# A change to a kernel

A Trainium2 kernel in Tile. Each change is traced through the code before it is run; then its result is given, and at the end why.

## The inputs

From the reference program:

~~~python
D_MODEL = 1024
BATCH = 1
SEQ = 256
DEPTH = 2
HEAD_DIM = 64
GDN_WIDTH = 3 * D_MODEL // 8
CONV_WIDTH = D_MODEL // 4
FOX_WIDTH = D_MODEL - GDN_WIDTH - CONV_WIDTH
MIX_WIDTH = GDN_WIDTH + CONV_WIDTH + FOX_WIDTH
GDN_HEADS = GDN_WIDTH // HEAD_DIM
FOX_HEADS = FOX_WIDTH // HEAD_DIM
GDN_SHORT_CONV = 4
GDN_CHUNK = 64
CONV_KERNEL = 31
FOX_BLOCK = 128
FFN_DENSE = ((8 * D_MODEL // 3 + 127) // 128) * 128
N_EXPERTS = 8
TOP_K = 2
FFN_EXPERT = 7 * D_MODEL // 2
MOE_BLOCK = 128
N_DENSE = (DEPTH + 1) // 2
N_MOE = DEPTH // 2
DEEPNORM_ALPHA = (2 * DEPTH) ** 0.25
DEEPNORM_BETA = (8 * DEPTH) ** -0.25
LN_EPS = 1e-5
NORM_EPS = 1e-6
IN_SIZES = (GDN_WIDTH, GDN_WIDTH, GDN_WIDTH, GDN_HEADS, GDN_HEADS, GDN_WIDTH,
            2 * CONV_WIDTH,
            FOX_WIDTH, FOX_WIDTH, FOX_WIDTH, FOX_HEADS)
IN_COLS = sum(IN_SIZES)
GRID_W = 64
CTX_LEN = 256
N_MIXERS = 4
Q_BLOCK = 128
ROPE_BASE = 10000.0
EPS = 1e-6
NEG_INF = -1e30
GQA_HEADS = 16
GQA_KV_HEADS = 4
def setup_inputs(seed=0):
    out = dict(first_inputs(seed))
    for name, value in second_inputs(seed + 1).items():
        if name != "x":
            out[name + "_2"] = value
    return out
def setup_inputs(seed=0):
    import zlib
    import numpy as np
    out = dict(_drawn_inputs(seed))
    spreads = {}
    factors = {'mix_scale': 3.266,
     'gdn_norm_w': 4.116,
     'cnv_dw_b': 5.077,
     'cnv_ln_g': 4.997,
     'cnv_ln_b': 8.0,
     'norm1_g_2': 8.0,
     'norm2_g_2': 6.481,
     'ffn_conv_b_2': 7.099,
     'gqa_q_norm_g_2': 8.0,
     'gqa_k_norm_g_2': 8.0,
     'mla_q_norm_g_2': 8.0,
     'mla_kv_norm_g_2': 8.0,
     'final_norm_g_2': 2.787}
    for name, (base, spread) in spreads.items():
        noise = np.random.default_rng([zlib.crc32(name.encode()), seed]).standard_normal(out[name].shape)
        drawn = base * np.exp(spread * noise) if base else spread * noise
        out[name] = jnp.asarray(drawn.astype(out[name].dtype))
    for name, factor in factors.items():
        out[name] = (out[name] * factor).astype(out[name].dtype)
    return out
~~~

## The kernel

This version passes the check below. Parts that the changes do not touch are left out, as marked.

~~~python
import math
from contextlib import ExitStack
import numpy as np
import concourse.bass as bass
import concourse.tile as tile
from concourse import mybir
F32 = mybir.dt.float32
R = mybir.dt.float32r
U32 = mybir.dt.uint32
AF = mybir.ActivationFunctionType
OP = mybir.AluOpType
AX = mybir.AxisListType
PSUM = bass.MemoryType.PSUM
D = 1024
T = 256
NK = 8
GH = 6
ALPHA = 4.0 ** 0.25
NF = 2816
FB = NF // 128
UP = 2 * NF
FE = 3584
NEG = -1e30
RB, WB = 5, 5
# ... lines 25 to 31 stand in the diff
PV = 112
QKD = 96
GSWAP = np.arange(64).reshape(2, 2, 16)[:, ::-1, :].reshape(64)
def rope_tables(rot):
    t = np.arange(T)
    row = (t // 64).astype(np.float32)
    col = (t % 64).astype(np.float32)
    half = rot // 2
    inv = (np.float32(10000.0) ** (-np.arange(0, half, 2, dtype=np.float32) / np.float32(half))).astype(np.float32)
    ar, ac = row[:, None] * inv, col[:, None] * inv
    ang = np.concatenate([ar, ar, ac, ac], -1)
    q = rot // 4
    sign = np.tile(np.repeat(np.array([-1.0, 1.0], np.float32), q), 2)
    return np.cos(ang), np.sin(ang) * sign
class Cols:
    def __init__(self):
        self.at = {}
        self.n = 0
        self.parts = []
    def add(self, name, a):
        a = np.asarray(a, np.float32)
        a = a.reshape(a.shape[0], -1)
        if a.shape[0] < 128:
            a = np.concatenate([a, np.zeros((128 - a.shape[0], a.shape[1]), np.float32)])
        self.at[name] = (self.n, a.shape[1])
        self.n += a.shape[1]
        self.parts.append(a)
    def array(self):
        return np.ascontiguousarray(np.concatenate(self.parts, 1))
def shape_constants():
    c = Cols()
    i = np.arange(128)
    same = (i[:, None] // 64) == (i[None, :] // 64)
    c.add("tri", i[:, None] <= i[None, :])
    c.add("trib", (i[:, None] <= i[None, :]) & same)
    c.add("onesb", same)
    c.add("ones", np.ones((128, 128)))
    c.add("bign", np.where((i[:, None] > i[None, :]) & same, 0.0, -NEG))
    c.add("bigt", np.where((i[:, None] <= i[None, :]) & same, 0.0, NEG))
    s = np.zeros((128, 6, 12))
    b = np.zeros((12, 6, 128))
    for j in range(6):
        for p in range(128):
            s[p, j, 2 * j + p // 64] = 1.0
            b[2 * j + p // 64, j, p] = 0.125 if j < 3 else 1.0
    c.add("sels", s)
    c.add("selb", b)
    masks = []
    for m in (1, 2, 4, 8, 16, 32):
        low = (i[:, None] // (2 * m) == i[None, :] // (2 * m)) & (i[:, None] % (2 * m) >= m) & (i[None, :] % (2 * m) < m)
        masks += [low, low.T]
    c.masks = np.ascontiguousarray(np.concatenate(masks, 1).astype(np.float32))
# ... lines 84 to 104 left out
def pack(inp):
    g = {k: np.asarray(v) for k, v in inp.items()}
    A = {}
# ... lines 108 to 125 left out
        for n, src in (("dwb", "cnv_dw_b"), ("lng", "cnv_ln_g"), ("lnb", "cnv_ln_b"), ("mix", "mix_scale")):
# ... lines 127 to 140 left out
        for n, src in (("dtb", "gdn_dt_bias"), ("fb", "fox_f_bias"), ("alog", "gdn_a_log"), ("nw", "gdn_norm_w")):
# ... lines 142 to 152 left out
        A[n] = g[n]
# ... lines 154 to 167 left out
    A["gqaout"] = pack_natural(g["gqa_w_out_2"][0], 2, 512)
# ... lines 169 to 174 left out
class Net:
    def __init__(self, tc, A, cat, pat, rat, es):
        self.tc, self.nc, self.A = tc, tc.nc, A
# ... lines 178 to 180 left out
        self.cp = pool("const", 1)
        self.raw = pool("raw", RB)
        self.wp = pool("wsplit", WB)
        self.xp = pool("xnat", 1)
        self.sp = pool("small", 4)
        self.ps = pool("mm", 6, space=PSUM)
        self.tp = pool("tp", 2, space=PSUM)
        self.C = self.V = self.Rw = self.M = None
        self.ident = self.cp.tile([128, 128], F32, name="ident")
        nc.sync.dma_start(self.ident, A["ident"])
        self.mh = self.cp.tile([128, 32], F32, name="mh")
        nc.vector.memset(self.mh, -0.5)
        self.one = self.cp.tile([128, 1], F32, name="one")
        nc.vector.memset(self.one, 1.0)
        self.side = iter(())
    def load_vectors(self):
        if self.V is None:
            for n, src in (("V", self.A["pv"]), ("Rw", self.A["rows"].partition_broadcast(128))):
                t = self.cp.tile([128, src.shape[-1]], F32, name=n)
                self.nc.sync.dma_start(t, src)
                setattr(self, n, t)
    def load_tables(self):
        if self.C is None:
            self.C = self.bp.tile([128, self.A["consts"].shape[1]], F32, name="C")
            self.nc.sync.dma_start(self.C, self.A["consts"])
    def load_masks(self):
        if self.M is None:
            self.M = self.bp.tile([128, 1536], mybir.dt.uint8, name="M")
            for o in (0, 1024):
                n = min(1024, 1536 - o)
                raw = self.raw.tile([128, 1024], F32, tag="raw", name="raw")
                self.nc.sync.dma_start(raw[:, :n], self.A["masks"][:, o:o + n])
                self.nc.vector.tensor_copy(self.M[:, o:o + n], raw[:, :n])
    def c(self, name, rows=128):
        o, n = self.cat[name]
        return self.C[:rows, o:o + n]
    def tab(self, name):
        o, n = self.cat[name]
        return self.T2[:, o:o + n]
    def v(self, name):
        o, n = self.pat[name]
        return self.V[:, o:o + n]
    def r(self, name):
        o, n = self.rat[name]
        return self.Rw[:, o:o + n]
    def bank(self, name="mm"):
        return self.ps.tile([128, 512], F32, tag="mm", name=name)
    def tbank(self, name="tp"):
        return self.tp.tile([128, 512], F32, tag="tp", name=name)
    def small(self, n, tag, bufs=None):
        return self.sp.tile([128, n], F32, tag=tag, name=tag, bufs=bufs)
    def unit(self, src, n, parts=1):
# ... lines 233 to 238 stand in the diff
        nc.vector.tensor_tensor(lo[:, :n], raw[:, :n], hi[:, :n].bitcast(F32), OP.subtract)
        return hi, lo
    def split(self, hi, lo, src):
        self.nc.scalar.activation(hi, src, AF.Copy)
        self.nc.vector.tensor_tensor(lo, src, hi.bitcast(F32), OP.subtract)
    def mm3(self, out, lh, ll, rh, rl, start, stop):
        mm = self.nc.tensor.matmul
        mm(out, lh, rh, start=start, stop=False)
        mm(out, lh, rl, start=False, stop=False)
        mm(out, ll, rh, start=False, stop=stop)
    def pow_m_half(self, t, n):
        self.nc.gpsimd.tensor_tensor(t, t, self.mh[:t.shape[0], :n], OP.pow)
    def transposed(self, x, tag):
        xT = [self.xt.tile([128, NK, T], R, tag=tag + n, name=tag + n) for n in "hl"]
        self.transposed_into(x, xT, 0)
        return xT
    def row(self, src):
        t = self.raw.tile([128, 1024], F32, tag="raw", name="row")
        self.nc.sync.dma_start(t, src.partition_broadcast(128))
        return t
    def layer_norm(self, y, kind, l, out=None):
        nc = self.nc
        g, b = self.row(self.A[f"ln_{kind}_g"][l:l + 1, :]), self.row(self.A[f"ln_{kind}_b"][l:l + 1, :])
        for t in range(2):
            st = self.sp.tile([128, 2, 6], F32, tag="bnst", name="bnst")
            for h in range(2):
                nc.vector.bn_stats(st[:, h, :], y[:, t, h * 512:(h + 1) * 512])
            mv = self.small(2, "bnmv")
            nc.vector.bn_aggr(mv, st.rearrange("p a b -> p (a b)"))
            rs = self.small(1, "bnrs")
            nc.vector.tensor_scalar(rs, mv[:, 1:2], 1e-5, None, OP.add)
            self.pow_m_half(rs, 1)
            nc.vector.scalar_tensor_tensor(y[:, t, :], y[:, t, :], mv[:, 0:1], g, OP.subtract, OP.mult)
            nc.vector.scalar_tensor_tensor((y if out is None else out)[:, t, :], y[:, t, :], rs, b, OP.mult, OP.add)
    def down_steps(self, lhs, src, order, fin):
        hi, lo = lhs
        acc = [[self.bank() for _ in range(2)] for _ in range(2)]
        for k in order:
            wh, wl = self.unit(src[k], 1024)
            for t in range(2):
                for h in range(2):
                    w = slice(h * 512, h * 512 + 512)
                    tk = slice(t * 128, t * 128 + 128)
                    self.mm3(acc[t][h], hi[:, k, tk], lo[:, k, tk], wh[:, w], wl[:, w], k == order[0], k == order[-1])
                    yield
        for t in range(2):
            for h in range(2):
                fin(t, h, acc[t][h])
    def down(self, lhs, src, fin):
        for _ in self.down_steps(lhs, src, range(lhs[0].shape[1]), fin):
            pass
    def mixer(self, l, x, xT):
        nc, tc = self.nc, self.tc
        mm = nc.tensor.matmul
        with ExitStack() as es:
# ... lines 294 to 342 left out
            def proj(jb):
                wh, wl = self.unit(wit[jb], 1024)
                ps = self.bank()[:, :T]
                for k in range(NK):
                    w = slice(k * 128, k * 128 + 128)
                    self.mm3(ps, wh[:, w], wl[:, w], xh[:, k, :], xl[:, k, :], k == 0, k == NK - 1)
# ... lines 349 to 374 left out
            def proj_natural(n, wsrc, dst):
                acc = [self.bank() for _ in range(2)]
                for kk in range(4):
                    wh, wl = self.unit(self.A[wsrc][kk], 2 * n)
                    for j in range(2):
                        k = 2 * kk + j
                        for t in range(2):
                            tk = slice(t * 128, t * 128 + 128)
                            self.mm3(acc[t][:, :n], xh[:, k, tk], xl[:, k, tk], wh[:, j * n:j * n + n],
                                     wl[:, j * n:j * n + n], k == 0, k == NK - 1)
# ... lines 385 to 635 left out
            for step in ORDER.split():
                name, _, arg = step.partition(":")
# ... lines 638 to 666 left out
            def beside(n):
                for _ in range(n):
                    next(out)
# ... lines 670 to 683 left out
            for c in range(4):
# ... lines 685 to 687 left out
                if c > 0:
# ... lines 689 to 692 left out
                    beside(1)
# ... lines 694 to 715 left out
                beside(1)
# ... lines 717 to 722 left out
            beside(2)
            conv_out(0)
            beside(3)
# ... lines 726 to 731 left out
    def residual(self, x):
        def fin(t, h, acc):
            xs = x[:, t, h * 512:h * 512 + 512]
            self.nc.vector.scalar_tensor_tensor(xs, xs, ALPHA, acc, OP.mult, OP.add)
        return fin
    def ffn(self, x, xT):
# ... lines 738 to 740 left out
        with ExitStack() as es:
# ... lines 742 to 746 left out
            def down(fb, hi, lo):
                wh, wl = self.unit(self.A["ffn2"][fb], 1024)
                for t in range(2):
                    for h in range(2):
                        self.mm3(acc[t][h], hi[:, t * 128:t * 128 + 128], lo[:, t * 128:t * 128 + 128],
                                 wh[:, h * 512:h * 512 + 512], wl[:, h * 512:h * 512 + 512], fb == 0, fb == FB - 1)
            for fb in range(FB):
                b = self.bank("ab")
                for j, n in enumerate(("ffn1", "ffn3")):
                    wh, wl = self.unit(self.A[n][fb], 1024)
                    for k in range(NK):
                        w = slice(k * 128, k * 128 + 128)
                        self.mm3(b[:, j * T:j * T + T], wh[:, w], wl[:, w], xh[:, k, :], xl[:, k, :], k == 0, k == NK - 1)
# ... lines 760 to 772 left out
            fin = self.residual(x)
            for t in range(2):
                for h in range(2):
                    fin(t, h, acc[t][h])
        self.layer_norm(x, "ffn", 0)
    def moe_unit(self, base, u):
        return self.unit(self.A["moe"][bass.ds(base + u * 128, 128), :], 1024)
    def dense_expert(self, p, base, gate, xT, ysum):
        nc = self.nc
        xh, xl = xT
        for g in range(7):
            sa = p.tile([128, 2, 512], F32, tag="dsa", name="dsa", bufs=1)
            for j in range(2):
                ab = [self.bank("dab") for _ in range(2)]
                for u in range(4):
                    wh, wl = self.moe_unit(base, g * 12 + j * 4 + u)
                    for kk in range(2):
                        k = 2 * u + kk
                        for t in range(2):
                            tk = slice(t * 128, t * 128 + 128)
                            self.mm3(ab[t], xh[:, k, tk], xl[:, k, tk], wh[:, kk * 512:kk * 512 + 512],
                                     wl[:, kk * 512:kk * 512 + 512], k == 0, k == NK - 1)
                    if u < 3:
                        yield
# ... lines 797 to 801 left out
                yield
# ... lines 803 to 811 left out
            for h in range(2):
                hs = slice(h * 512, h * 512 + 512)
                yb = [self.bank("dy") for _ in range(2)]
                for f in range(0, 4, 2):
                    wh, wl = self.unit(w2[:, f:f + 2, hs], 1024, 2)
                    for kk in range(2):
                        for t in range(2):
                            tk = slice(t * 128, t * 128 + 128)
                            self.mm3(yb[t], hi[:, f + kk, tk], lo[:, f + kk, tk], wh[:, kk * 512:kk * 512 + 512],
                                     wl[:, kk * 512:kk * 512 + 512], f + kk == 0, f + kk == 3)
                    if f == 0:
                        yield
                for t in range(2):
                    nc.vector.scalar_tensor_tensor(ysum[:, t, hs], yb[t], gate[t], ysum[:, t, hs], OP.mult, OP.add)
                yield
    def moe(self, x, keep):
# ... lines 828 to 830 left out
        right = lambda es, name, bufs=1: es.enter_context(tc.tile_pool(name=name, bufs=bufs, side="right"))
        with ExitStack() as es, ExitStack() as er:
            p1 = es.enter_context(tc.tile_pool(name="moer", bufs=1))
            tail = self.tail(2)
            self.xt = right(er, "xtm")
# ... lines 836 to 844 left out
            next(tail)
# ... lines 846 to 919 left out
            pg = right(er, "moegx")
            gx = [pg.tile([128, NK, T], R, name=f"gx{v}") for v in range(2)]
            dp = right(er, "moed")
            dense = self.dense_expert(dp, base[0], [gsel[:, t, 0:1] for t in range(2)], xT, ysum)
            with tc.tile_pool(name="moeg", bufs=1) as p:
                xnh = p.tile([128, 2, D], R, name="xnh")
                xnl = p.tile([128, 2, D], R, name="xnl")
                self.split(xnh, xnl, x)
                Pa = p.tile([128, 2, 2, 128], R, name="Pa")
                Ps = p.tile([128, 2, 5, 128], R, name="Ps")
                slot = lambda q, t: Pa[:, t, q - 1, :] if q < 3 else Ps[:, t, q - 3, :]
                for q in range(1, 8):
                    for t in range(2):
                        nc.vector.tensor_scalar(slot(q, t), self.c("iota" if q < 3 else "iota64"), pos[:, t, q:q + 1], None, OP.is_equal)
                next(dense)
                for k in range(NK):
                    b = self.bank("gx")
                    for v, src in enumerate((xnh, xnl)):
                        for t in range(2):
                            mm(b[:, v * T:v * T + T], src[:, t, k * 128:k * 128 + 128], Pa[:, t, :, :], start=t == 0, stop=t == 1)
                    nc.scalar.activation(gx[0][:, k, :], b[:, :T], AF.Copy)
                    nc.vector.tensor_copy(gx[1][:, k, :], b[:, T:])
                next(dense)
                for k in range(NK):
                    for v, src in enumerate((xnh, xnl)):
                        b = self.bank("gx")
                        for t in range(2):
                            mm(b[:, :320], src[:, t, k * 128:k * 128 + 128], Ps[:, t, :, :64], start=t == 0, stop=t == 1)
                        (nc.vector.tensor_copy if v else nc.scalar.copy)(gxs[:, k, :, 64 * v:64 * v + 64],
                                                                         b[:, :320].rearrange("p (a b) -> p a b", a=5))
                next(dense)
                gb = self.tbank()
                for q in range(1, 8):
                    for t in range(2):
                        mm(gb[:, q:q + 1], slot(q, t).bitcast(F32), gsel[:, t, q:q + 1], start=t == 0, stop=t == 1)
                nc.vector.tensor_copy(gslot[:, 1:], gb[:, 1:8])
                for q in range(1, 8, 2):
                    n = min(2, 8 - q)
                    b = self.tbank()
                    for j in range(n):
                        for t in range(2):
                            nc.tensor.transpose(b[:, j * T + t * 128:j * T + t * 128 + 128], slot(q + j, t).bitcast(F32), ident)
                    nc.scalar.activation(PT[:, q - 1:q - 1 + n, :], b[:, :n * T].rearrange("p (a b) -> p a b", a=n), AF.Copy)
            em = es.enter_context(ExitStack())
            p = em.enter_context(tc.tile_pool(name="moe", bufs=2))
            credit = 0.0
            rest = None
            def sparse_unit(q, u):
                nonlocal credit, rest
                credit += BESIDE[q > 2]
                while credit > 0:
                    if rest is None:
                        credit -= BESIDE[2]
                        if next(dense, 0) == 0:
# ... lines 974 to 982 stand in the diff
                s = slice((q - 1) * 128, q * 128)
                def product(out, k, lh, w, ws, start, stop):
                    if q < 3:
                        self.mm3(out, lh[0], lh[1], w[0][:, ws], w[1][:, ws], start, stop)
                    else:
                        mm(out, lh, w[0][:, ws], start=start, stop=False)
                        mm(out, lh, w[1][:, ws], start=False, stop=stop)
                def down(g, h):
                    for f in range(4):
                        w = sparse_unit(q, g * 12 + 8 + f)
                        lh = (h[0][:, f, :], h[1][:, f, :]) if q < 3 else h[:, f, :]
                        for z in range(2):
                            product(yb[z], f, lh, w, slice(z * 512, z * 512 + 512), g + f == 0, g == 6 and f == 3)
                def up(g):
                    sa = p.tile([128, 2, 512], F32, tag="esa", name="esa")
                    for j in range(2):
                        ab = self.bank("ab")
                        for u in range(4):
                            w = sparse_unit(q, g * 12 + j * 4 + u)
                            for kk in range(2):
                                k = 2 * u + kk
                                lh = (gx[0][:, k, s], gx[1][:, k, s]) if q < 3 else gxs[:, k, q - 3, :]
                                product(ab, k, lh, w, slice(kk * 512, kk * 512 + 512), k == 0, k == NK - 1)
                        if q >= 3:
                            nc.scalar.activation(sa[:, j, :], ab, AF.Copy)
                        elif j == 0:
                            nc.scalar.activation(sa[:, 0, :], ab, AF.Silu)
                        else:
                            nc.vector.tensor_tensor(sa[:, 0, :], sa[:, 0, :], ab, OP.mult)
                    return sa
                def turn(sa):
                    tb = self.tbank()
                    if q < 3:
                        for f in range(4):
                            nc.tensor.transpose(tb[:, f * 128:f * 128 + 128], sa[:, 0, f * 128:f * 128 + 128], ident)
                        hi = p.tile([128, 4, 128], R, tag="ehi", name="ehi")
                        lo = p.tile([128, 4, 128], R, tag="elo", name="elo")
                        self.split(hi, lo, tb.rearrange("p (a b) -> p a b", a=4))
                        return hi, lo
                    for j in range(2):
                        for f in range(4):
                            o = (4 * j + f) * 64
                            mm(tb[:, o:o + 64], sa[:, j, f * 128:f * 128 + 128], self.c("fold"), start=True, stop=True)
                    hf = p.tile([128, 4, 64], F32, tag="ehf", name="ehf")
                    tv = tb.rearrange("p (j f s) -> p j f s", j=2, f=4)
                    nc.scalar.activation(hf, tv[:, 0], AF.Silu)
                    nc.vector.tensor_tensor(hf, hf, tv[:, 1], OP.mult)
                    hl = p.tile([128, 4, 128], R, tag="ehi", name="ehl")
                    self.split(hl[:, :, :64], hl[:, :, 64:], hf)
                    return hl
                last = None
                for g in range(7):
                    sa = up(g)
                    if last is not None:
                        down(g - 1, turn(last))
                    last = sa
                    if g == 3 and q < 7:
                        base.append(load_base(q + 1))
                down(6, turn(last))
                yh = p.tile([128, D], R, tag="yh", name="yh", bufs=1)
                yl = p.tile([128, D], R, tag="yl", name="yl", bufs=1)
                for h in range(2):
                    hs = slice(h * 512, h * 512 + 512)
                    nc.scalar.activation(yh[:, hs], yb[h], AF.Copy, scale=gslot[:, q:q + 1])
                    nc.vector.scalar_tensor_tensor(yl[:, hs], yb[h], gslot[:, q:q + 1], yh[:, hs].bitcast(F32), OP.mult, OP.subtract)
                for t in range(2):
                    for h in range(2):
                        hs = slice(h * 512, h * 512 + 512)
                        b = self.tbank()
                        tk = slice(t * 128, t * 128 + 128)
                        mm(b, PT[:, q - 1, tk], yh[:, hs], start=True, stop=False)
                        mm(b, PT[:, q - 1, tk], yl[:, hs], start=False, stop=True)
                        nc.vector.tensor_tensor(ysum[:, t, hs], ysum[:, t, hs], b, OP.add)
            for q in range(1, 8):
                expert(q)
# ... lines 1058 to 1063 stand in the diff
                    with tc.If(over[q - 1] > 0), ExitStack() as eo:
                        self.xt = right(eo, "xto")
                        for _ in self.dense_expert(right(eo, "moeo"), base[q], [gov[:, t, q:q + 1] for t in range(2)],
                                                   self.transposed(x, "x"), ysum):
                            pass
            self.layer_norm(ysum, "ffn", 1, x)
    def context_project(self, pool, nat, va):
        nc = self.nc
        ctx = pool.tile([128, 2, D], F32, name="ctxin", bufs=1)
        nc.sync.dma_start(ctx, self.A["ctx"].rearrange("(t p) d -> p t d", p=128))
        hT = pool.tile([128, NK, T], F32, name="ctxT", bufs=1)
        yield
        yield from self.modulated_steps(pool, [ctx[:, 0, :], ctx[:, 1, :]], (hT,), 0, 0, 0, "cc")
        for q in (2, 0, 1):
            acc = [self.bank("cq") for _ in range(2)]
            for u in range(4):
                raw = self.raw.tile([128, 1024], F32, tag="raw", name="raw")
                nc.sync.dma_start(raw, self.A["gqain"][4 * q + u])
                for j in range(2):
# ... lines 1083 to 1089 stand in the diff
        kv = right(keep, "ctxkv")
        self.ctx_out = kv.tile([128, 2, D], F32, name="ctxo")
        va = kv.tile([128, 2, 256], F32, name="gva")
        keys = self.gqa_keys(kv)
        self.ctx_kv = keys, va
        with ExitStack() as es:
            nat = self.gqa_tiles(right(es, "ctxn"))
            with ExitStack() as ep:
                yield from self.context_project(right(ep, "ctxp", 2), nat, va)
            pool = right(es, "ctxa", 2)
            yield from self.key_steps(pool, nat, 0, keys)
            for a in (0, 8):
                yield from self.query_steps(pool, nat, 0, a)
            yield from self.context_attend(pool, nat, keys, va, self.ctx_out)
    def natural(self, *a, **k):
        for _ in self.natural_steps(*a, **k):
            pass
    def natural_steps(self, hT, src, n, groups, emit, tiles=(0, 1), nk=NK, kk=2):
        hi, lo = hT
        step = (n + 511) // 512
        w = n // step
        for q in range(groups):
            acc = {t: [self.bank() for _ in range(step)] for t in tiles}
            for u in range(nk // kk):
                wh, wl = self.unit(src[q * (nk // kk) + u], kk * n)
                for j in range(kk):
                    k = kk * u + j
                    for t in tiles:
                        tk = slice(t * 128, t * 128 + 128)
                        for z in range(step):
                            ws = slice(j * n + z * w, j * n + z * w + w)
                            self.mm3(acc[t][z][:, :w], hi[:, k, tk], lo[:, k, tk], wh[:, ws], wl[:, ws], k == 0, k == nk - 1)
                if u == nk // kk - 1:
                    for t in tiles:
                        for z in range(step):
                            emit(q * step + z, t, acc[t][z][:, :w])
                yield
    def natural_tiles(self, hT, ws, n, emit, tiles):
        hi, lo = hT
        for t in tiles:
            acc = self.bank()[:, :n]
            for k in range(NK):
                tk = slice(t * 128, t * 128 + 128)
# ... lines 1133 to 1144 stand in the diff
                        tk = slice(t * 128, t * 128 + 128)
                        self.mm3(acc[t], hi[:, k, tk], lo[:, k, tk], wh[:, kk * 512:kk * 512 + 512], wl[:, kk * 512:kk * 512 + 512],
                                 k == 0, k == NK - 1)
                    if k < NK - 1:
                        yield
            for t in tiles:
                fin(t, h, acc[t])
            yield
    def ada(self, todo):
        nc = self.nc
        done = None
        cols = {}
        def columns(l, sec, h, acc):
            b = self.tbank()
            for i, v in enumerate(acc):
                for k in range(4):
                    nc.tensor.matmul(b[:, 4 * i + k:4 * i + k + 1], acc[v][:, k * 128:k * 128 + 128], self.one, start=True, stop=True)
            for i, v in enumerate(acc):
                if h == 0:
                    cols[l, sec, v] = self.cp.tile([128, NK], F32, name=f"ada{l}{sec}{v}")
                self.ada_column(l, sec, h, cols[l, sec, v], b[:, 4 * i:4 * i + 4])
                if h:
                    self.mod[l, sec, v] = cols[l, sec, v]
        for l, sec, vecs in todo:
            for h in range(2):
                acc = {v: self.adap.tile([128, 512], F32, tag="acc" + v, name="acc" + v) for v in vecs}
                for u in range(4):
                    raw = self.ada_unit(l, sec, u, h)
                    for j in range(2):
                        for v in vecs:
                            r = raw[:, j * 512:j * 512 + 512]
                            s = self.silu[v][:, 2 * u + j:2 * u + j + 1]
                            if u + j == 0:
                                nc.vector.tensor_scalar(acc[v], r, s, None, OP.mult)
                            else:
                                nc.vector.scalar_tensor_tensor(acc[v], r, s, acc[v], OP.mult, OP.add)
                            yield
                    if u == 2 and done is not None:
                        columns(*done)
                        done = None
                done = (l, sec, h, acc)
        columns(*done)
    def column(self, *key):
        while key not in self.mod:
            next(self.side)
        return self.mod[key]
    def fill(self, n):
        for _ in range(n):
            if next(self.side, 0) == 0:
                self.side = iter(())
                return
# ... lines 1196 to 1206 left out
    def ada_products(self, l, sec):
# ... lines 1208 to 1210 left out
        def finish(h):
            row = self.raw.tile([128, 1024], F32, tag="raw", name="arow")[:2, :512]
            nc.scalar.activation(row, acc[h], AF.Copy)
            yield
# ... lines 1215 to 1220 left out
        for h in range(2):
            acc[h] = self.bank("ada")[:2, :]
            for u in range(4):
                raw = self.ada_unit(l, sec, u, h)
                for j in range(2):
                    nc.tensor.matmul(acc[h], self.silus2[:, 2 * u + j, :], raw[:, j * 512:j * 512 + 512], start=u + j == 0, stop=u + j == 4)
                yield
        last = [finish(h) for h in range(2)]
        next(last[0])
        next(last[1])
        yield
        for f in last:
            next(f, None)
            yield
        for v in cols:
            self.mod[l, sec, v] = cols[v]
    def ada_unit(self, l, sec, u, h):
        raw = self.raw.tile([128, 1024], F32, tag="raw", name="raw")
        self.nc.sync.dma_start(raw.rearrange("p (k d) -> p k d", k=2),
                               self.A[f"ada{l}"][sec, 2 * u:2 * u + 2, :, h * 512:h * 512 + 512].rearrange("k p d -> p k d"))
        return raw
# ... lines 1242 to 1244 left out
        at = sec * NK + 4 * h
# ... lines 1246 to 1251 left out
    def adas(self, todo):
        with self.tc.tile_pool(name="ada", bufs=2) as self.adap:
# ... lines 1254 to 1275 left out
        nc.scalar.activation(sq, src, AF.Square, accum_out=ss)
# ... lines 1277 to 1282 left out
    def modulated_steps(self, pool, xs, hT, at, l, which, v):
# ... lines 1284 to 1292 left out
        for k in range(0, NK, 2):
# ... lines 1294 to 1303 left out
            yield
# ... lines 1305 to 1345 left out
    def query_steps(self, pool, nat, s, a):
        for t in range(2):
            self.head_norm(pool, nat[t], t, s, a, a + 8)
            yield
# ... lines 1350 to 1357 left out
    def key_steps(self, pool, nat, s, keys):
        nc = self.nc
        kh, kl = keys
        for t in range(2):
            self.head_norm(pool, nat[t], t, s, 16, 20)
            yield
        for _ in range(4):
            yield
# ... lines 1366 to 1377 left out
        yield
    def attend(self, pool, oT, at, heads, logits, value, nb, beside, prepare, copies):
# ... lines 1380 to 1416 left out
            on = pool.tile([128, 2, 512], F32, tag="on", name="on", bufs=1)
# ... lines 1418 to 1428 left out
        for i in range(-2, heads + 1):
            for step, h in ((prepare, i + 2), (score, i + 1), (mix, i - 1), (turn, i)):
                if 0 <= h < heads:
                    r = step(h)
                    if step is prepare:
                        pre[h] = r
            if i >= 0:
                next(beside, None)
# ... lines 1437 to 1449 left out
    def gqa_attend(self, pool, oT, at, nat, keys, values, beside):
# ... lines 1451 to 1464 left out
        self.attend(pool, oT, at, 16, logits, lambda h, kb: values[kb // 2][:, kb % 2, (h // 4) * 64:(h // 4) * 64 + 64], 4, beside,
                    prepare, (nc.scalar.copy, nc.scalar.copy))
    def context_attend(self, pool, nat, kv, va, out):
# ... lines 1468 to 1508 left out
        for i in range(-2, 17):
            for step, h in ((prepare, i + 2), (score, i + 1), (mix, i - 1), (turn, i)):
                if 0 <= h < 16:
                    step(h)
                    yield
# ... lines 1514 to 1520 left out
    def up_products(self, l, fb, hT, cols, ws, out):
        for j in range(2):
            wh, wl = ws[j]
            for k in range(NK):
                w = slice(k * 128, k * 128 + 128)
                self.mm3(out[j], wh[:, w], wl[:, w], hT[0][:, k, cols], hT[1][:, k, cols], k == 0, k == NK - 1)
    def up_weights(self, l, fb):
        return [self.unit(self.A[f"up{l}"][fb + FB * j], 1024) for j in range(2)]
# ... lines 1529 to 1543 left out
        hi = pool.tile([128, n], R, tag="chi", name="chi", bufs=8 if streams > 1 else 4)
# ... lines 1545 to 1547 left out
    def conv_ffn_pair(self, pool, S, hT, mod_last):
# ... lines 1549 to 1562 left out
        def down(gi, h):
# ... lines 1564 to 1566 left out
            for f in range(g[0], g[-1], 2):
                wh, wl = self.unit(self.A["dn0"][f:f + 2, :, hs].rearrange("f p d -> p f d"), 1024, 2)
                for j in range(2):
                    hi, lo = H[f + j]
                    for t in range(4):
                        tk = slice(t * 128, t * 128 + 128)
                        self.mm3(acc[t], hi[:, tk], lo[:, tk], wh[:, j * 512:j * 512 + 512], wl[:, j * 512:j * 512 + 512],
# ... lines 1574 to 1589 left out
        ws = [self.unit(self.A["dn0"][f], 1024) for f in groups[-1]]
        for t in range(4):
            tk = slice(t * 128, t * 128 + 128)
            for h in range(2):
                hs = slice(h * 512, h * 512 + 512)
                acc = self.bank("acc")
                for f, (wh, wl) in zip(groups[-1], ws):
                    self.mm3(acc, H[f][0][:, tk], H[f][1][:, tk], wh[:, hs], wl[:, hs], f == groups[-1][0], f == groups[-1][-1])
# ... lines 1598 to 1601 left out
    def conv_ffn_last(self, pool, S, hT):
        acc = [[self.bank("acc") for _ in range(2)] for _ in range(2)]
        pend = []
        def down(fb, hi, lo):
            wh, wl = self.unit(self.A["dn1"][fb], 1024)
            for t in range(2):
                for h in range(2):
                    self.mm3(acc[t][h], hi[:, t * 128:t * 128 + 128], lo[:, t * 128:t * 128 + 128],
                             wh[:, h * 512:h * 512 + 512], wl[:, h * 512:h * 512 + 512], fb == 0, fb == FB - 1)
        for fb in range(FB):
            b = self.bank("ab")
            ps = [b[:, :T], b[:, T:]]
            self.up_products(1, fb, hT, slice(0, T), self.up_weights(1, fb), ps)
            pend.append((fb, *self.glu(pool, 1, fb, ps, 1)))
            if len(pend) > 2:
                down(*pend.pop(0))
        row = self.gate_row(pool, self.column(1, 5, "c"))
        ws = [self.unit(self.A["dn1"][fb], 1024) for fb, _, _ in pend]
        for t in range(2):
            tk = slice(t * 128, t * 128 + 128)
            for h in range(2):
                hs = slice(h * 512, h * 512 + 512)
                for (fb, hi, lo), (wh, wl) in zip(pend, ws):
                    self.mm3(acc[t][h], hi[:, tk], lo[:, tk], wh[:, hs], wl[:, hs], False, fb == FB - 1)
                self.gate_add(pool, row, S[t], h, acc[t][h])
    def lora(self, pool, nat, n, gcol, hT):
        nc = self.nc
        hi, lo = hT
        for t, a in enumerate(nat):
            rs = self.rms_rows(pool, a, n, "lsq")
            nc.vector.tensor_scalar(a, a, rs, None, OP.mult)
        for s in range(0, len(nat), 2):
            for k in range(n // 128):
                b = self.tbank()
                for t in range(2):
                    nc.tensor.transpose(b[:, t * 128:t * 128 + 128], nat[s + t][:, k * 128:k * 128 + 128], self.ident)
                tk = slice(s * 128, s * 128 + T)
                nc.scalar.activation(hi[:, k, tk], b[:, :T], AF.Copy, scale=gcol[:, k:k + 1])
                nc.vector.scalar_tensor_tensor(lo[:, k, tk], b[:, :T], gcol[:, k:k + 1], hi[:, k, tk].bitcast(F32), OP.mult, OP.subtract)
    def split_tile(self, pool, shape, name):
        return [pool.tile(shape, R, name=name + n, bufs=1) for n in ("h", "l")]
    def second(self, x, out, keep):
        nc, tc = self.nc, self.tc
        with ExitStack() as es:
            sp = es.enter_context(tc.tile_pool(name="second", bufs=1))
            ctx = sp.tile([128, 2, D], F32, name="ctx")
            nc.sync.dma_start(ctx, self.A["ctx"].rearrange("(t p) d -> p t d", p=128))
            self.T2 = sp.tile([128, self.A["tables"].shape[1]], F32, name="T2")
            nc.sync.dma_start(self.T2, self.A["tables"])
            S = [ctx[:, 0, :], ctx[:, 1, :], x[:, 0, :], x[:, 1, :]]
            W = [sp.tile([128, NK, 2 * T], R, name="w" + n) for n in "hl"]
            self.gqa_layer(S, W, keep)
            self.mla_layer(S, W, out)
    def gqa_layer(self, S, W, keep):
        tc = self.tc
        with ExitStack() as es:
            with ExitStack() as e2:
                pool = e2.enter_context(tc.tile_pool(name="gqa", bufs=2))
                nat, keys, va = self.gqa_tiles(pool), self.gqa_keys(pool), pool.tile([128, 2, 256], F32, name="gva", bufs=1)
# ... lines 1661 to 1667 stand in the diff
                self.modulated(pool, S[2:], W, T, 0, 0, "c")
                for _ in range(4):
                    next(beside)
                project = lambda q: self.natural(W, self.A["gqain"][4 * q:4 * q + 4], 512, 1, lambda _, t, a: self.gqa_keep(nat, va, q, t - 2, a),
                                                 (2, 3))
                project(2)
                k = self.key_steps(pool, nat, 1, keys)
                next(k), next(k)
                project(0)
                for _ in k:
                    pass
                for _ in self.query_steps(pool, nat, 1, 0):
                    pass
                project(1)
                for _ in self.query_steps(pool, nat, 1, 8):
                    pass
                self.gqa_attend(pool, W, T, nat, [self.ctx_kv[0], keys], [self.ctx_kv[1], va], beside)
                for _ in beside:
                    pass
                row = self.gate_row(pool, self.column(0, 2, "c"))
                for _ in self.half_down(W, self.A["gqaout"], (2, 3), fin):
                    pass
            keep.close()
            self.adap = es.enter_context(tc.tile_pool(name="ada1", bufs=2))
            self.side = self.ada(self.ADA1)
            pool = es.enter_context(tc.tile_pool(name="cffn0", bufs=2))
            self.modulated(pool, S[:2], W, 0, 0, 1, "cc")
            self.conv_ffn_pair(pool, S, W, lambda: self.modulated(pool, S[2:], W, T, 0, 1, "c"))
            self.drain()
    def mla_layer(self, S4, W, out):
        nc, tc = self.nc, self.tc
        S = S4[2:]
        with ExitStack() as es:
            p1 = es.enter_context(tc.tile_pool(name="mlakv", bufs=1))
            kn = p1.tile([128, 4, 16, QKD], F32, name="mkn")
            va = p1.tile([128, 4, D], F32, name="mva")
            qn = p1.tile([128, 2, 16, QKD], F32, name="mqn")
            with ExitStack() as e2:
                pool = e2.enter_context(tc.tile_pool(name="mlap", bufs=2))
                hT = W
                ck = [pool.tile([128, 288], F32, tag="ck", name="ck", bufs=4) for _ in range(4)]
                def keep(t, a):
                    nc.scalar.activation(ck[t], a, AF.Copy)
                    kr = ck[t][:, 256:288]
                    if t >= 2:
                        r2 = pool.tile([128, 1, 32], F32, tag="kr", name="kr")
                        tk = slice((t - 2) * 32, (t - 2) * 32 + 32)
                        self.rotate(pool, r2, kr[:, None, :], self.tab("cos32")[:, tk], self.tab("sin32")[:, tk], 32, 1, "krt")
                        kr = r2[:, 0, :]
                    nc.gpsimd.tensor_copy(kn[:, t, :, 64:], kr[:, None, :].to_broadcast([128, 16, 32]))
                ws = [self.unit(self.A["mlakv"][u], 576) for u in range(4)]
                for s, v in enumerate(("cc", "c")):
                    self.modulated(pool, S4[2 * s:2 * s + 2], hT, s * T, 1, 0, v)
                    self.natural_tiles(hT, ws, 288, keep, (2 * s, 2 * s + 1))
                cq = [pool.tile([128, 384], F32, tag="cq", name="cq") for _ in range(2)]
                ws = [self.unit(self.A["mlaq"][u], 768) for u in range(4)]
# ... lines 1724 to 1730 left out
                self.natural(cT, self.A["ukv"], 512, 4, emit, tiles=range(4), nk=2)
# ... lines 1732 to 1739 left out
            oT = W
# ... lines 1741 to 1764 left out
            for _ in self.half_down(oT, self.A["mlaout"], (0, 1), lambda t, h, a: self.gate_add(pool, row, S[t], h, a)):
                pass
        with ExitStack() as es:
            pool = es.enter_context(tc.tile_pool(name="cffn1", bufs=3))
            self.modulated(pool, S, W, 0, 1, 1, "c")
            self.conv_ffn_last(pool, S, W)
        self.finish(S, out)
    def finish(self, S, out):
        nc = self.nc
        with ExitStack() as es:
            pool = es.enter_context(self.tc.tile_pool(name="fin", bufs=2))
# ... lines 1776 to 1789 left out
    def tail(self, sec):
        steps = self.ada_products(0, sec)
        for _ in range(9):
            next(steps)
# ... lines 1794 to 1797 left out
    def program(self, out):
        x = self.load_x()
        with ExitStack() as keep:
            with ExitStack() as es:
# ... lines 1802 to 1811 left out
                self.moe(x, keep)
            self.second(x, out, keep)
# ... lines 1814 to 1818 left out
    A = {k: nc.dram_tensor(f"in_{k}_dram", v.shape, mybir.dt.from_np(v.dtype), kind="ExternalInput").ap() for k, v in arrays.items()}
# ... lines 1820 to 1825 left out
~~~

## The check

Each version is built for the chip and then run in the instruction-level simulator with its race detector on. The run must end, and the outputs must be finite and agree with the reference within bounds. A version can fail by a data race, a semaphore race, a deadlock, NaN or inf, wrong values, a read of memory that it has not written, or a refusal by the build. The simulator fills memory that was never written with NaN and refuses most reads of bytes that still belong to an earlier tile. Tile gives a tile its slot at its first write; tiles of one tag take their slots in the order in which the code first writes them, while other ready work may be reordered; a deadlock over slots is found when the kernel is built.

## Change 1, to the kernel above

~~~diff
--- before.py
+++ after.py
@@ -25,7 +25,7 @@
 ORDER = """par p:0 p:1 p:2 gates p:3 log tables p:4 sq:0 p:5 sums sq:1 sq:2 p:6 sq:3 p:7 sq:4 p:8 sq:5 invn p:15 dec:0 p:16 dec:1 tn
 p:17 dec:2 nrm:3 nrm:4 nrm:5 p:18 nrm:0 nrm:1 nrm:2 v:0 masks p:9 v:1 p:10 sc:0 p:11 sc:1 p:12 sc:2 p:13 lf:0 eg:0 p:14 lf:1 eg:1 foxv lf:2 eg:2
 k:0 k:1 mixed qg og:0 og:1"""
-BESIDE = (0.08, 0.51, 1.2, 0.9)
+BESIDE = (0.08, 0.51, 1.2, 1.25)
 CAPS = (256, 128, 128, 64, 64, 64, 64, 64)
 NW = (402, 384)
 NGATE = 18
@@ -233,6 +233,9 @@
         nc = self.nc
         raw = self.raw.tile([128, 1024], F32, tag="raw", name="raw")
         nc.sync.dma_start(raw.rearrange("p (a b) -> p a b", a=parts) if parts > 1 else raw[:, :n], src)
+        return self.unit_split(raw, n)
+    def unit_split(self, raw, n):
+        nc = self.nc
         hi = self.wp.tile([128, 1024], R, tag="hi", name="hi")
         nc.scalar.activation(hi[:, :n], raw[:, :n], AF.Copy)
         lo = self.wp.tile([128, 1024], R, tag="lo", name="lo")
@@ -974,9 +977,10 @@
                             er.close()
                             rest = self.context(keep, right)
                     else:
-                        credit -= BESIDE[3]
-                        if next(rest, 0) == 0:
+                        step = next(rest, 0)
+                        if step == 0:
                             break
+                        credit -= step or BESIDE[3]
                 return self.moe_unit(base[q], u)
             def expert(q):
                 yb = [self.bank("y") for _ in range(2)]
@@ -1058,6 +1062,10 @@
             for _ in rest:
                 pass
             em.close()
+            pa = right(keep, "ahead")
+            self.ahead = [pa.tile([128, 1024], F32, name=f"ahead{u}") for u in range(2)]
+            for u in range(2):
+                nc.sync.dma_start(self.ahead[u], self.A["gqaout"][u])
             over = [nc.values_load(sci[0:1, q:q + 1], min_val=0, max_val=256) for q in range(1, 9)]
             with tc.If(over[7] > 0):
                 for q in range(1, 7):
@@ -1083,7 +1091,7 @@
                     k = 2 * u + j
                     for t in range(2):
                         nc.tensor.matmul(acc[t], hT[:, k, t * 128:t * 128 + 128], raw[:, j * 512:j * 512 + 512], start=k == 0, stop=k == NK - 1)
-                    yield
+                    yield 0.8
             for t in range(2):
                 self.gqa_keep(nat, va, q, t, acc[t])
     def context(self, keep, right):
@@ -1133,12 +1141,12 @@
                 w = slice(k % 2 * n, k % 2 * n + n)
                 self.mm3(acc, hi[:, k, tk], lo[:, k, tk], ws[k // 2][0][:, w], ws[k // 2][1][:, w], k == 0, k == NK - 1)
             emit(t, acc)
-    def half_down(self, lhs, src, tiles, fin):
+    def half_down(self, lhs, src, tiles, fin, ahead=()):
         hi, lo = lhs
         for h in range(2):
             acc = {t: self.bank() for t in tiles}
             for u in range(4):
-                wh, wl = self.unit(src[4 * h + u], 1024)
+                wh, wl = self.unit_split(ahead[u], 1024) if h == 0 and u < len(ahead) else self.unit(src[4 * h + u], 1024)
                 for kk in range(2):
                     k = 2 * u + kk
                     for t in tiles:
@@ -1661,7 +1669,7 @@
                 self.transposed_into(self.ctx_out, W, 0)
                 row = self.gate_row(pool, self.column(0, 2, "cc"))
                 fin = lambda t, h, a: self.gate_add(pool, row, S[t], h, a)
-                beside = self.half_down(W, self.A["gqaout"], (0, 1), fin)
+                beside = self.half_down(W, self.A["gqaout"], (0, 1), fin, self.ahead)
                 for _ in range(8):
                     next(beside)
                 self.rotations(pool)
~~~

### Trace

1. Inventory of the diff.
- `BESIDE[3]` goes from 0.9 to 1.25: the cost of one context step beside the sparse experts.
- `unit` is cut in two. `unit_split(raw, n)` writes tags `hi` and `lo` of pool `wsplit`.
- `sparse_unit`: the cost is charged after the step, as `step or BESIDE[3]`.
- `moe`: new right-side pool `ahead` on `keep`, two F32 tiles [128, 1024] (4 KiB per partition each), two sync DMAs from `gqaout[0]` and `gqaout[1]`.
- `context_project`: `yield` becomes `yield 0.8`.
- `half_down`: new argument `ahead=()`; for h == 0 and u < 2 it splits the loaded tile instead of calling `unit`.
- `gqa_layer`: the context half_down receives `self.ahead`.

2. `unit`. The order stays raw tile, DMA, `hi` by ScalarE, `lo` by VectorE. `unit_split` defines its own `nc`, and its `raw[:, :n]` reads only what was loaded: with parts=2 every caller passes n = 1024, so the rearranged DMA fills all 1024 columns. It returns `hi, lo` as before, since the two trailing statements and the return now belong to `unit_split`. Every existing caller gets the same instructions.

3. The sentinel in `sparse_unit`. Can a real step be taken for the end? A bare `yield` gives None, and `None == 0` is False; 0.8 is not 0 either. Exhaustion gives 0 and breaks. None charges 1.25 and 0.8 charges 0.8, so each turn of `while credit > 0` reduces credit or breaks. The value 0.8 reaches this point because `context` uses `yield from self.context_project(...)`. The local name `step` shadows nothing read in the function. After exhaustion credit stays positive, and each later call breaks at once.

4. Does `rest` still exist when `for _ in rest` runs? While `rest is None` the cost is `BESIDE[2]` = 1.2, untouched. Dense steps: per g, 2·4 + 2·2 = 12, so 84 over seven g; three are taken earlier, which leaves 81, about 97 credit. Experts 1 and 2 give 2·84·0.08 = 13.4. Experts 3 to 7 give 5·84·0.51 = 214. Dense therefore ends in the second expert of the 0.51 group, at the same unit as before, and `er.close()` and `self.context` come there unchanged. `gx` lives in `er` and is used only for q < 3, which is over by then. About 130 credit remains for the context.

5. Context steps now cost more on average. 24 projection steps take 19.2 credit. `context_attend` has 64 steps, thus 80 credit. The key, query and modulated steps add some 20 to 30. That is near 130; a remainder is possible. `for _ in rest: pass` drains it before `em.close()`, so `ctx_out`, `keys` and `va` are complete in either case.

6. Can the new interleaving exhaust PSUM slots? In `expert`, `yb` holds two `mm` banks across the expert and `ab` one; `context_project` holds two in `acc`. That is 5 of 6. The tiles of `turn` and of the final scatter (`tbank`) are opened and consumed without a `sparse_unit` between. The context steps already fell at arbitrary places among these units, and their own holdings do not change; only the phase shifts. What `context_attend` keeps across a yield stands in omitted lines and stays unverified, though a phase shift does not raise the sum of the two maxima.

7. `raw`: `context_project` keeps one raw tile across its yield between j = 0 and j = 1. A `moe_unit` in between takes another. If a cost of 0.8 makes a second step due later, at 0.51 credit per unit one or two units pass: at most three raws pending out of five, and the split of each unit does not depend on the context raw. The context matmul reading that raw needs only its own `acc`, whose slot was obtained at k = 0. No cycle appears.

8. Pool order for `ahead`. On the right side at that point: `er` is closed, the inner stacks of `context` are closed by exhaustion, and `ctxkv` remains on `keep`. `right(keep, "ahead")` lands above it. The later `xto` and `moeo` pools go on `eo`, above `ahead`, and close first. `keep.close()` then removes `ahead` before `ctxkv`: last in, first out. `right` defaults to bufs=1, and the names `ahead0`, `ahead1` differ just as `gx0`, `gx1` do in the printed comprehension, so the tiles do not share one slot.

9. Who may still use those bytes? They overlap regions of the closed context or expert pools. The DMA is the first write, and Tile makes it wait for the releases of the older tiles. It sits outside `tc.If`, so the load happens whether or not `over[7] > 0`; the branch touches neither tile. Is a read after the If covered? Tile tracks the RAW from DMA to activation, with the full semaphore count.

10. Contents. `A["gqaout"]` is `pack_natural(..., 2, 512)`, read in `half_down` as `src[4*h+u]`. For h = 0, u = 0, 1 that is index 0 and 1, exactly what was loaded, [128, 1024] each. For u = 2, 3 `u < len(ahead)` is False and `unit` runs; for h = 1 the first test is False. The conditional expression evaluates only one side, so no raw tile is wasted.

11. Lifetime. The generator is stepped by `for _ in range(8): next(beside)`. The h = 0 pass has seven inner yields and one after `fin`, eight in all, so both reads of `ahead` come well before `keep.close()`. The second `half_down` call and the MLA one take the default `()`. `self.ahead` is set unconditionally in `moe`, which `program` runs before `second`.

12. Operands. ScalarE reads F32 in SBUF and writes R in SBUF; VectorE subtracts as before. Both are the same forms as for a raw tile.

13. Space. 8 KiB more per partition lies beside the `second` and `gqa` pools. Printed there: raw 20, wsplit 40, `W` 32, `ctx` 8, x 8, `ctxo` 8, the two `gva` 4 KiB. The sizes of `nat`, keys, tables and attention scratch are omitted, so no total can be formed. At the opening itself `em` and the context's inner pools are gone, which leaves room there.

14. Weighing. No printed line yields a fault. The riskiest new access is the read of `self.ahead[u]` in `half_down`; it is closed by the unconditional `nc.sync.dma_start(self.ahead[u], self.A["gqaout"][u])` and by `keep.close()` coming later. The residual risks are an SBUF refusal in `gqa_layer` and a slot cycle from the shifted phase. The forecast is that the version passes.

Verdict before the run: it passes the check (chance of passing: 89 in 100).

### Result

The version passed the check.

## Why change 1 passed

A near version deadlocked:

~~~text
DeadlockException: Deadlock detected!
Tile hi_16781 (needed by I-16738, BassTileConditionalBlock from kernel.py::1064) is waiting for a slot of tag 'hi' (without tag= or offset=, a tile's tag is its name) of pool 'wsplit' (bufs=5); only 4 of that tag's slots are held (by hi_16604, hi_16610, hi_16616, hi_16622), but this control-flow block can't start until as many are free as its body uses.
If the tiles on a line above must be live at the same time, raise bufs= for their tag or give some of them another tag.
  line 1823, in kernel: with tile.TileContext(nc) as tc:
~~~

From that version to this one:

~~~diff
--- before.py
+++ after.py
@@ -234,4 +234,7 @@
         raw = self.raw.tile([128, 1024], F32, tag="raw", name="raw")
         nc.sync.dma_start(raw.rearrange("p (a b) -> p a b", a=parts) if parts > 1 else raw[:, :n], src)
+        return self.unit_split(raw, n)
+    def unit_split(self, raw, n):
+        nc = self.nc
         hi = self.wp.tile([128, 1024], R, tag="hi", name="hi")
         nc.scalar.activation(hi[:, :n], raw[:, :n], AF.Copy)
@@ -1060,5 +1063,8 @@
                 pass
             em.close()
-            self.ahead = [self.unit(self.A["gqaout"][u], 1024) for u in range(4)]
+            pa = right(keep, "ahead")
+            self.ahead = [pa.tile([128, 1024], F32, name=f"ahead{u}") for u in range(2)]
+            for u in range(2):
+                nc.sync.dma_start(self.ahead[u], self.A["gqaout"][u])
             over = [nc.values_load(sci[0:1, q:q + 1], min_val=0, max_val=256) for q in range(1, 9)]
             with tc.If(over[7] > 0):
@@ -1141,5 +1147,5 @@
             acc = {t: self.bank() for t in tiles}
             for u in range(4):
-                wh, wl = ahead[u] if ahead and h == 0 else self.unit(src[4 * h + u], 1024)
+                wh, wl = self.unit_split(ahead[u], 1024) if h == 0 and u < len(ahead) else self.unit(src[4 * h + u], 1024)
                 for kk in range(2):
                     k = 2 * u + kk
~~~

The version holds because nothing taken from `wsplit` stays live across `with tc.If(over[7] > 0)`. Early tiles come from their own pool, `pa = right(keep, "ahead")`, and receive only raw F32 by DMA. The split waits until `half_down` runs `self.unit_split(ahead[u], 1024)`, after the block, and each `hi`/`lo` pair is then freed by its matmuls.

The near version ran `self.unit(self.A["gqaout"][u], 1024)` four times just before the block. Each call took one `hi` slot of five, and the last readers were in `half_down`, after the block. The message names these four holders, `hi_16604` to `hi_16622`, and gives the rule: the control-flow block cannot start until as many slots are free as its body uses. The body runs `dense_expert`, which calls `self.unit` many times, so it likely counts all five slots while one was free. The block waited for slots whose readers came behind it. `lo` was likely held the same way; the message does not name it.

Neither `ahead0` nor `ahead1` shares a tag with anything in the body. Their pool opens after `em.close()` and closes with `keep.close()`, after both reads.

On a chip. No chip run of this version is shown, and a pass in the simulator leaves that open.

The trace in hindsight. The forecast was right. Steps 8 to 11 carried it: own pool, unconditional loads, matching indices, both reads inside the eight `next(beside)` calls. Step 9 came nearest the real risk with "the branch touches neither tile", but no step asked which slots are held when the conditional block must start. Step 2 is false in "the two trailing statements and the return": four statements move with that return, namely two tile calls, the activation and the subtraction. The recounts of 84 and 81 dense steps, about 130 credit left, 24 and 64 context steps, and eight yields agree with the code. Steps 5, 6 and 13 leaned on omitted lines for the context steps, the banks of `context_attend` and the SBUF total; the pass settles the space and slot-cycle doubts for this build.

To carry over. When tiles are prefetched before a Tile conditional block and read after it, count per tag the slots they hold against the slots the block's body uses. A separate pool for the raw data, with the split done after the block, keeps the shared tag free.
